# A change to a kernel

A Trainium2 kernel in raw Bass. Each change is traced through the code before it is run; then its result is given, and at the end why.

## The inputs

From the reference program:

~~~python
D_MODEL = 1024
BATCH = 1
SEQ = 512
DEPTH = 1
N_BRANCH = 4
BRANCH_WIDTH = D_MODEL // 4
HEAD_DIM = 64
N_HEADS_SB = BRANCH_WIDTH // HEAD_DIM
N_HEADS_FOX = BRANCH_WIDTH // HEAD_DIM
D_CONV_A = BRANCH_WIDTH
D_SB = N_HEADS_SB * HEAD_DIM
D_FOX = N_HEADS_FOX * HEAD_DIM
D_CONF = BRANCH_WIDTH
CONV_A_WIDTH = 3
CONF_WIDTH = 31
Q_BLOCK = 128
D_IN_PROJ = 3 * D_CONV_A + 3 * D_SB + 3 * D_FOX + N_HEADS_FOX + 2 * D_CONF
N_GROUPS = 4
EXPERTS_PER_GROUP = 8
N_EXPERTS = N_GROUPS * EXPERTS_PER_GROUP
TOP_K_IN_GROUP = 2
D_EXPERT = D_MODEL // 4
EPS = 1e-6
kernel_name = "hybrid_gated_mixers_hmoe"
_drawn_inputs = setup_inputs
def setup_inputs(seed: int = 0) -> dict:
    key = jax.random.key(seed)
    ks = jax.random.split(key, 24)
    f32 = jnp.float32
    def nrm(k, shape, fan_in):
        return jax.random.normal(k, shape, f32) * (fan_in ** -0.5)
    def gain(k, shape):
        return 1.0 + 0.02 * jax.random.normal(k, shape, f32)
    def small(k, shape):
        return 0.02 * jax.random.normal(k, shape, f32)
    return {
        "x": jax.random.normal(ks[0], (BATCH, SEQ, D_MODEL), f32),
        "mix_norm_g": gain(ks[1], (DEPTH, D_MODEL)),
        "w_in": nrm(ks[2], (DEPTH, D_MODEL, D_IN_PROJ), D_MODEL),
        "b_forget": jax.random.uniform(ks[3], (DEPTH, N_HEADS_FOX), f32, 1.0, 5.0),
        "conv_a_w": nrm(ks[4], (DEPTH, CONV_A_WIDTH, D_CONV_A), CONV_A_WIDTH),
        "conf_dw_w": nrm(ks[5], (DEPTH, CONF_WIDTH, D_CONF), CONF_WIDTH),
        "conf_dw_b": small(ks[6], (DEPTH, D_CONF)),
        "conf_ln_g": gain(ks[7], (DEPTH, D_CONF)),
        "conf_ln_b": small(ks[8], (DEPTH, D_CONF)),
        "w_branch": nrm(ks[9], (DEPTH, N_BRANCH, BRANCH_WIDTH, D_MODEL), BRANCH_WIDTH),
        "w_gate": nrm(ks[10], (DEPTH, N_BRANCH, D_MODEL, D_MODEL), D_MODEL),
        "b_gate": small(ks[11], (DEPTH, N_BRANCH, D_MODEL)),
        "w_out": nrm(ks[12], (DEPTH, D_MODEL, D_MODEL), D_MODEL),
        "ffn_norm_g": gain(ks[13], (DEPTH, D_MODEL)),
        "w_router_group": nrm(ks[14], (DEPTH, D_MODEL, N_GROUPS), D_MODEL),
        "w_router_expert": nrm(ks[15], (DEPTH, D_MODEL, N_GROUPS, EXPERTS_PER_GROUP), D_MODEL),
        "w_expert_gate": nrm(ks[16], (DEPTH, N_EXPERTS, D_MODEL, D_EXPERT), D_MODEL),
        "w_expert_up": nrm(ks[17], (DEPTH, N_EXPERTS, D_MODEL, D_EXPERT), D_MODEL),
        "w_expert_down": nrm(ks[18], (DEPTH, N_EXPERTS, D_EXPERT, D_MODEL), D_EXPERT),
        "final_norm_g": gain(ks[19], (D_MODEL,)),
    }
def setup_inputs(seed=0):
    import zlib
    import numpy as np
    out = dict(_drawn_inputs(seed))
    spreads = {}
    factors = {'conf_dw_b': 2.875,
     'conf_ln_g': 4.015,
     'conf_ln_b': 11.432,
     'b_gate': 5.959,
     'final_norm_g': 7.978,
     'ffn_norm_g': 3.2}
    for name, (base, spread) in spreads.items():
        noise = np.random.default_rng([zlib.crc32(name.encode()), seed]).standard_normal(out[name].shape)
        drawn = base * np.exp(spread * noise) if base else spread * noise
        out[name] = __import__('jax').numpy.asarray(drawn.astype(out[name].dtype))
    for name, factor in factors.items():
        out[name] = (out[name] * factor).astype(out[name].dtype)
    return out
~~~

## The kernel

This version passes the check below. Parts that the changes do not touch are left out, as marked.

~~~python
from contextlib import ExitStack
import numpy as np
import concourse.bass as bass
from concourse import mybir
from concourse.alu_op_type import AluOpType as ALU
ACT = mybir.ActivationFunctionType
AX = mybir.AxisListType
F32 = mybir.dt.float32
F32R = mybir.dt.float32r
BF16 = mybir.dt.bfloat16
I32 = mybir.dt.int32
class Steps:
    def __init__(self, eng, sem):
        self.eng, self.sem, self.n = eng, sem, 0
    def mark(self, ins):
        ins.then_inc(self.sem, 1)
        self.n += 1
        return self.n
    def done(self, n=None):
        self.eng.wait_ge(self.sem, self.n if n is None else n)
    def link(self, ins):
        self.mark(ins)
        self.done()
def hybrid_trunk(nc, x, mix_norm_g, w_in, b_forget, conv_a_w, conf_dw_w, conf_dw_b, conf_ln_g,
                 conf_ln_b, w_branch, w_gate, b_gate, w_out, ffn_norm_g, w_router_group,
                 w_router_expert, w_expert_gate, w_expert_up, w_expert_down, final_norm_g, out):
    P = 128
    T, D = x.shape[1], x.shape[2]
    NT = T // P
    KC = D // P
    NB = w_branch.shape[1]
    BW = w_branch.shape[2]
    BJ = BW // P
    NH = b_forget.shape[1]
    HD = BW // NH
    NE = w_expert_gate.shape[1]
# ... lines 37 to 68 left out
    xn_dram = nc.dram_tensor("xn_dram", (T, D), F32, kind="Internal").ap()
    y_dram = nc.dram_tensor("y_dram", (2 * T, D), F32, kind="Internal").ap()
    main = ExitStack()
    with main:
        def region():
            return ExitStack()
        def sb(ctx, name, shape, dt=F32):
            return ctx.enter_context(nc.sbuf_tensor(name, [P] + list(shape), dt))
        def sem(name):
# ... lines 78 to 84 stand in the diff
        maskb = sb(main, "maskb", [P], BF16)
        strictb = sb(main, "strictb", [P], BF16)
        oneb = sb(main, "oneb", [P], BF16)
        eps = sb(main, "eps", [1])
        stat = sb(main, "stat", [3, NT])
        gmix = sb(main, "gmix", [KC])
        NROW = CA_W + CF_W + 3
        ch = sb(main, "ch", [BJ, NROW])
# ... lines 93 to 98 left out
        wr = sb(main, "wr", [KC, NG + NE])
        gffn_t = sb(main, "gffn_t", [KC])
        sq_part = sb(main, "sq_part", [NT, CG])
        cw = sb(main, "cw", [2, NT])
        SLOT = P // 2
        NPAIR = NE // 2
        slots = sb(main, "slots", [NPAIR + 1], I32)
        toks = sb(main, "toks", [NPAIR + 1], I32)
# ... lines 107 to 112 stand in the diff
        causal_r = sb(main, "causal_r", [T], F32R)
        dq = sb(main, "dq", [NT, NH])
        small = sb(main, "small", [2, 5])
        mix = region()
        yh = sb(mix, "yh", [NB, BJ, T], F32R)
        yl = sb(mix, "yl", [NB, BJ, T], F32R)
        first = region()
        junk = sb(first, "junk", [D])
# ... lines 121 to 132 left out
        dcum = sb(mix, "dcum", [NH, T])
# ... lines 134 to 157 left out
        moe = region()
        UNIT_E = KC * FE
        NU = 16
        ring_d = sb(moe, "ring_d", [4, UNIT_E])
        x2 = sb(moe, "x2", [NT, D])
        ring_a = sb(moe, "ring_a", [2, UNIT_E])
        xg = sb(moe, "xg", [2, D])
# ... lines 165 to 182 left out
        ro = sb(moe, "ro", [2, NT, NE])
        rv = sb(moe, "rv", [NT, 2, NE], F32R)
        rs = sb(moe, "rs", [14, NT])
        rc = sb(moe, "rc", [5, NE])
        rank = sb(moe, "rank", [NT, 2])
        rmask = sb(moe, "rmask", [NT, NE], BF16)
        gfin = sb(moe, "gfin", [D])
        hot = sb(moe, "hot", [NT, 2, P], F32R)
        xT = sb(moe, "xT", [KC, P])
        act_g = sb(moe, "act_g", [FE])
# ... lines 193 to 198 stand in the diff
        S = {name: sem(name) for name in (
            "pool_step act_step dve_step consts small_in tabs_ready x0 x1 x2s x3 sq_done root xn_ready "
            "xt_psum xt_hi xt_ready raw0 raw1 br0 br1 hi_ready split_ready unit_used "
            "tabs_psum free_p0 free_p1 "
            "ln_in ln_mean ln_cent ln_sq ln_var ln_root ln_norm ln_act y_ready ya ya_hi ya_split bf_in ff_abs ff_ln "
            "fbc_ready dc_psum dc_out dq_psum dq_out "
            "z_psum sp_min sp_ln sp_max sp_mask acc_done w_exp w_mask o_hi o_split wv_done "
# ... lines 206 to 220 stand in the diff
            n = UNIT_OF[name]
            eng.wait_ge(proj_free[n % 2], 2 * (n // 2 + 1))
        STEPS = NH * NT
# ... lines 224 to 238 left out
            return h // per, (h % per) * HD
        BR0 = 4
# ... lines 241 to 258 stand in the diff
            for t in range(NT):
                sp_e.dma_start(xt[:, t, :], x_v[t]).then_inc(x_in[t], 16)
# ... lines 261 to 268 left out
            sp_e.dma_start(bf[:, :], b_forget.to_broadcast([P, NH])).then_inc(S["bf_in"], 16)
# ... lines 270 to 284 left out
            def load_expert(w, kind, e, c=0):
                slot, n = ring_at(c, w)
                src = (eg_v, eu_v, ed_v)[kind]
# ... lines 288 to 302 stand in the diff
                    s = (GATE0 + cg) % 2
                    sp_e.wait_ge(S["split_ready"], g * CG + LOOP0 + cg - 1)
# ... lines 305 to 307 left out
                                   w_branch_v[g, :, :, cg * UC:(cg + 1) * UC]).then_inc(br_full[s], 16)
                    if (g > 1 or cg >= 2) and early < EARLY:
# ... lines 310 to 315 stand in the diff
            sp_e.wait_ge(S["split_ready"], OUT0 - 1)
            halves = (raw_full[s], br_full[s])
            for n in range(2):
                c = slice(n * KC // 2, (n + 1) * KC // 2)
                sp_e.dma_start(raw[:, s, n * KC // 2 * UC:(n + 1) * KC // 2 * UC].rearrange("p (c n) -> p c n", c=KC // 2),
                               w_out_v[:, c, 0:UC]).then_inc(halves[n], 16)
# ... lines 322 to 328 left out
            for t in range(NT):
                sp_e.wait_ge(S["xn2_scaled"], t + 1)
                sp_e.dma_start(xn_dram[t * P:(t + 1) * P, :], xn2[:, t, :]).then_inc(S["xn_out"], 16)
            for w in range(AFTER_GATES + 1, AFTER_OUT):
                load_unit_no(w)
            sp_e.dma_start(gfin[:, :], final_norm_g.rearrange("(o d) -> o d", o=1).to_broadcast([P, D])).then_inc(S["gfin_in"], 16)
            sp_e.wait_ge(S["lg_ps"], 1)
            load_unit_no(AFTER_OUT)
# ... lines 337 to 372 stand in the diff
        def _(pool):
            st = Steps(pool, S["pool_step"])
            def select(t, cols, op, fill_v, base, step, mult, view=None):
                ap = t[:, 0:cols] if view is None else view
                return pool.affine_select(out=ap, in_=ap, compare_op=op, fill=fill_v, base=base,
                                          pattern=[[step, cols]], channel_multiplier=mult)
            for t, v in ((ident, 0.0), (causal, 1.0), (neg_tri, -1.0), (neg_one, -1.0), (avg, 1.0 / BW),
                         (maskb, 0.0), (strictb, 1.0), (oneb, 1.0), (eps, EPS)):
# ... lines 381 to 385 left out
            st.mark(pool.iota(row_no[:, :, :], pattern=[[2 * P, NT], [1, 2]], base=-UNUSED, channel_multiplier=2,
                              allow_small_or_imprecise_dtypes=True))
# ... lines 388 to 395 left out
            pool.sem_inc(S["consts"], 1)
# ... lines 397 to 399 left out
            for j in range(BJ):
                st.link(pool.tensor_scalar(axb[:, j, :], ca[:, j, 0:T], ch[:, j, 0:1], None, ALU.mult))
                for i in range(1, CA_W):
                    st.link(pool.tensor_scalar(gs[:, i % 2, :], ca[:, j, i:i + T], ch[:, j, i:i + 1], None, ALU.mult))
                    st.link(pool.tensor_tensor(axb[:, j, :], axb[:, j, :], gs[:, i % 2, :], ALU.add))
                pool.tensor_tensor(axb[:, j, :], axb[:, j, :], ab[:, j, :], ALU.mult).then_inc(S["ya"], 1)
            for j in range(BJ):
                pool.wait_ge(S["ya_hi"], j + 1)
                pool.tensor_tensor(yl[:, 0, j, :], axb[:, j, :], yh[:, 0, j, :].bitcast(F32), ALU.subtract).then_inc(S["ya_split"], 1)
            for n in range(STEPS):
                h, kt, q0 = stick_step(n)
                pool.wait_ge(S["sp_max"], n + 1)
# ... lines 412 to 417 stand in the diff
            last_token = pool.to_reg(T - 1)
# ... lines 419 to 467 stand in the diff
            def split_hi(u, n):
                s = u % 2
# ... lines 470 to 474 left out
                act.activation(wh[:, s, 0:n], raw[:, s, 0:n], ACT.Copy).then_inc(S["hi_ready"], 1)
            act.preload_act_table(ACT.Sqrt)
            for t in range(NT):
                act.wait_ge(x_in[t], 16)
                act.activation(junk[:, :], xt[:, t, :], ACT.Square, accum_out=stat[:, 0, t:t + 1]).then_inc(S["sq_done"], 1)
                act.wait_ge(S["sq_done"], t + 1)
                if t == 0:
                    act.wait_ge(S["consts"], 1)
                act.activation(stat[:, 1, t:t + 1], stat[:, 0, t:t + 1], ACT.Sqrt, bias=eps[:, 0:1], scale=1.0 / D).then_inc(S["root"], 1)
            act.wait_ge(S["g_in"], 32)
            for c in range(KC):
                act.wait_ge(S["xt_psum"], c + 1)
                act.activation(xh[:, c, :], bank[(c + 4) % 8][:, :], ACT.Copy, scale=gmix[:, c:c + 1]).then_inc(S["xt_hi"], 1)
# ... lines 488 to 490 left out
            def x_hi_part(k, part):
# ... lines 492 to 500 left out
                act.activation(wh[:, s, part_of], raw[:, s, part_of], ACT.Copy).then_inc(S["hi_ready" if part else "hi_part"], 1)
            split_hi(1, KC * PROJ[1][2])
            for u, (name, _, cols) in enumerate(PROJ):
# ... lines 504 to 506 left out
                if name in ("u", "ax", "ab", "sk", "fk"):
                    dst = {"u": cu[:, :, CF_W - 1:], "ax": axb, "ab": ab, "sk": k_s, "fk": k_f}[name]
                    for j in range(BJ):
                        act.activation(dst[:, j, :], pair[j][:, :], ACT.Copy).then_inc(free, 1)
# ... lines 511 to 513 left out
                elif name in ("sq", "fq"):
                    for j in range(BJ):
                        act.activation({"sq": q_s, "fq": q_f}[name][:, j, :], pair[j][:, :], ACT.Copy, scale=SCALE).then_inc(free, 1)
                elif name == "sv":
                    for j in range(2):
                        act.activation(sv[:, 2 * j:2 * j + 2, :], pair[j][:, :].rearrange("p (t n) -> p t n", t=2), ACT.Copy).then_inc(free, 1)
                elif name == "fv":
                    for t in range(NT):
                        ins = act.activation(fv[:, t, :], bank[4 + t][:, 0:BW], ACT.Copy)
# ... lines 523 to 557 left out
            for n in range(STEPS + 1):
                if n < STEPS:
# ... lines 560 to 565 left out
                    act.activation(gs[:, n % 2, :], bank[6 + n % 2][:, :], ACT.Identity, scale=-1.0,
                                   bias=bg_neg[:, g * KC + d:g * KC + d + 1]).then_inc(S["xg_neg"], 1)
# ... lines 568 to 572 left out
                    act.activation(lg[:, 0:m], lg[:, 0:m], ACT.Exp, bias=small[:, n % 2, 2:3],
                                   accum_out=small[:, n % 2, 3:4]).then_inc(S["l_exp"], 1)
# ... lines 575 to 578 left out
                    k, part = (n + 3) // 2, (n + 1) % 2
# ... lines 580 to 602 left out
            def gate_sigmoid(g, cg):
                for m in range(2):
# ... lines 605 to 607 left out
                    act.activation(gs[:, m, :], bank[m][:, :], ACT.Sigmoid,
                                   bias=bg[:, bass.ds(d, 1)]).then_inc(S["gate_mul"], 1)
            def gate_hi(g, cg):
# ... lines 611 to 614 left out
                act.activation(wh[:, s, :], raw[:, s, :], ACT.Copy).then_inc(S["hi_ready"], 1)
            act.wait_ge(S["xb_ps"], STEPS)
            act.wait_ge(S["xg_free"], STEPS)
# ... lines 618 to 622 left out
            for c in range(KC):
                act.wait_ge(S["h_add"], 2 * KC - (KC - 1 - c))
                act.activation(xh[:, c, :], hsum[:, c, :], ACT.Copy).then_inc(S["h_hi"], 1)
            def squares(cg):
                act.wait_ge(S["x2_ready"], 2 * (cg + 1))
                for t in range(NT):
                    if NT * cg + t >= 2:
                        act.wait_ge(S["sq2"], NT * cg + t - 1)
                    act.activation(bank[7][:, t % 2 * UC:(t % 2 + 1) * UC], x2[:, t, cg * UC:(cg + 1) * UC], ACT.Square,
                                   accum_out=sq_part[:, t, cg:cg + 1]).then_inc(S["sq2"], 1)
            def router_input(cg):
                c = 2 * cg
                act.wait_ge(S["xt2_ps"], c + 1)
                act.activation(xt2[:, c % 4, :], bank[4][:, :], ACT.Copy).then_inc(S["xt2_a"], 1)
# ... lines 637 to 645 left out
            act.activation(stat[:, 1, :], stat[:, 0, :], ACT.Sqrt, bias=eps[:, 0:1], scale=1.0 / D).then_inc(S["root2"], 1)
            router_input(CG - 1)
            act.wait_ge(S["recip2"], 1)
            for t in range(NT):
                act.activation(xn2[:, t, :], x2[:, t, :], ACT.Copy, scale=stat[:, 2, t:t + 1]).then_inc(S["xn2_scaled"], 1)
            act.wait_ge(S["lg_d"], 1)
            act.activation(rg[:, 3, :, :], rg[:, 2, :, :], ACT.Exp).then_inc(S["lg_act"], 1)
            act.wait_ge(S["lg_e"], 1)
# ... lines 654 to 670 stand in the diff
            with act.If(most > SLOT):
# ... lines 672 to 686 stand in the diff
            def stt(out_, a, s, b, o0, o1):
                return dve.scalar_tensor_tensor(out=out_, in0=a, scalar=s, in1=b, op0=o0, op1=o1)
            def lo(dst, src, hi):
                return dve.tensor_tensor(dst, src, hi.bitcast(F32), ALU.subtract)
# ... lines 691 to 694 left out
            def residual(cg):
                if cg == 0:
                    dve.wait_ge(S["x2_in"], 16 * NT)
                for b in range(2):
                    dve.wait_ge(S["out_ps"], 2 * cg + b + 1)
                    cols = slice(cg * UC, (cg + 1) * UC)
                    dve.tensor_tensor(x2[:, 2 * b:2 * b + 2, cols], x2[:, 2 * b:2 * b + 2, cols],
                                      bank[2 * (cg % 2) + b][:, :].rearrange("p (t n) -> p t n", t=2), ALU.add).then_inc(S["x2_ready"], 1)
# ... lines 703 to 706 left out
            for t in range(NT):
                dve.wait_ge(S["root"], t + 1)
                st.link(dve.reciprocal(stat[:, 2, t:t + 1], stat[:, 1, t:t + 1]))
                dve.tensor_scalar(xt[:, t, :], xt[:, t, :], stat[:, 2, t:t + 1], None, ALU.mult).then_inc(S["xn_ready"], 1)
            for c in range(KC):
                dve.wait_ge(S["xt_hi"], c + 1)
                stt(xl[:, c, :], bank[(c + 4) % 8][:, :], gmix[:, c:c + 1], xh[:, c, :].bitcast(F32), ALU.mult, ALU.subtract).then_inc(S["xt_ready"], 1)
# ... lines 714 to 716 left out
            def x_lo_part(k, part):
                s = (GATE0 + k) % 2
                dve.wait_ge(S["hi_ready" if part else "hi_part"], (GATE0 if part else 0) + k + 1)
                part_of = slice(part * HALF, (part + 1) * HALF)
                ins = lo(wl[:, s, part_of], raw[:, s, part_of], wh[:, s, part_of])
                if part:
                    ins.then_inc(S["split_ready"], 1)
# ... lines 724 to 745 left out
            for u, (name, _, cols) in enumerate(PROJ):
# ... lines 747 to 773 left out
                if name == "sk":
# ... lines 775 to 778 left out
                    for h in range(NH):
                        for n in range(2):
                            ins = dve.tensor_copy(fbc[n][:, h, :, :], ff_parts[:, n, :, h:h + 1].bitcast(F32).to_broadcast([P, NT, P]))
# ... lines 782 to 802 left out
            for n in range(STEPS + 1):
                if n < STEPS:
# ... lines 805 to 831 left out
                    k, part = (n + 3) // 2, (n + 1) % 2
# ... lines 833 to 916 left out
            def slot_hits():
                for t in range(NT):
                    for j in range(2):
                        ins = dve.tensor_scalar(hot[:, t, j, :], slot_no[:, :], rank[:, t, j:j + 1], None, ALU.is_equal)
                ins.then_inc(S["hot_ready"], 1)
            def slot_columns(n):
                table = bank[7][:, 256:256 + NE].rearrange("p (e h) -> p h e", h=2)
                for h in range(2):
                    half = slice(h * SLOT, (h + 1) * SLOT)
                    dve.tensor_scalar(slots[half, 0:NPAIR], table[half, h, :], float(UNUSED), None, ALU.add).then_inc(S["slots_in"], 1)
                dve.wait_ge(S["slots_in"], n)
                dve.tensor_scalar(toks[:, 0:NPAIR], slots[:, 0:NPAIR], 1, None, ALU.arith_shift_right).then_inc(S["idx_ready"], 1)
            slot_hits()
            dve.wait_ge(S["slot_ps"], 1)
            slot_columns(2)
            def x_out(E, b):
                dve.wait_ge(S["xt_ps"], E * 2 + (b + 1))
                dve.tensor_tensor(xT[:, 4 * b:4 * b + 4, :], bank[b][:, :].rearrange("p (c s) -> p c s", s=P),
                                  gffn_p[:, 4 * b:4 * b + 4].unsqueeze(2).to_broadcast([P, 4, P]), ALU.mult).then_inc(S["xe"], 1)
# ... lines 936 to 948 left out
            def overflow_column():
                dve.wait_ge(S["slot_ps"], 2)
                st.link(dve.tensor_tensor(rc[:, 1, :], bank[7][:, 256:256 + NE], rc[:, 3, :], ALU.mult))
                st.link(dve.reduce_sum(rs[:, 13, 0:1], rc[:, 1, :], AX.X))
                dve.tensor_scalar(slots[:, NPAIR:NPAIR + 1], rs[:, 13, 0:1], float(UNUSED), None, ALU.add).then_inc(S["slots_in"], 1)
                dve.wait_ge(S["slots_in"], 3)
                dve.tensor_scalar(toks[:, NPAIR:NPAIR + 1], slots[:, NPAIR:NPAIR + 1], 1, None, ALU.arith_shift_right).then_inc(S["over_ready"], 1)
            def combine_weights():
                dve.wait_ge(S["lg_act"], 1)
                st.link(dve.reduce_sum(rs[:, 6, :], rg[:, 3, :, :], AX.X))
                st.link(dve.reciprocal(rs[:, 7, :], rs[:, 6, :]))
                dve.wait_ge(S["lg_act"], 2)
                st.link(dve.tensor_scalar(rs[:, 8, :], rs[:, 5, :], 1.0, None, ALU.add))
# ... lines 962 to 989 stand in the diff
            most = dve.value_load(flag[0:1, 0:1], min_val=0, max_val=T)
# ... lines 991 to 1017 stand in the diff
                seq = []
                for lh, ll, rh, rlo in pairs:
                    seq += [(lh, rh), (lh, rlo), (ll, rh)]
                for n, (a, b) in enumerate(seq):
# ... lines 1022 to 1247 left out
            for t in range(NT):
                for t2 in range(t + 1):
                    nc.tensor.matmul(bank[7][:, t * NE:(t + 1) * NE], strictb[:, :] if t2 == t else oneb[:, :], rmask[:, t2, :], start=t2 == 0, stop=t2 == t)
            for t in range(NT):
                last = nc.tensor.matmul(bank[7][:, NT * NE:(NT + 1) * NE], oneb[:, :], rmask[:, t, :], start=t == 0, stop=t == NT - 1)
            last.then_inc(S["rank_ps"], 1)
            def slot_products():
# ... lines 1255 to 1262 stand in the diff
                    if k % 4 == 3:
# ... lines 1264 to 1276 stand in the diff
                    w_u = [loaded(h, 1).rearrange("p (c f) -> p c f", f=FE) for h in halves]
                    for k in range(KC):
                        if k % 4 == 0:
                            pe.wait_ge(S["xe"], E * 2 + (k // 4 + 1))
                        for m, w in enumerate((w_g, w_u)):
                            for h in halves:
                                half = slice(h * SLOT, (h + 1) * SLOT)
# ... lines 1284 to 1292 stand in the diff
                    for m in range(FE // P):
                        last = nc.tensor.transpose(bank[4][:, m * P:(m + 1) * P], hid[:, :].rearrange("p (n m) -> p m n", m=FE // P)[:, m, :], ident[:, :])
# ... lines 1295 to 1301 stand in the diff
                        for m in range(FE // P):
                            for h in halves:
                                half = slice(h * SLOT, (h + 1) * SLOT)
                                last = nc.tensor.matmul(bank[5 + b][half, :], hidT[:, m, half], w_d[h][:, m, b * T:(b + 1) * T],
                                                        start=m == 0, stop=m == FE // P - 1)
                        last.then_inc(S["y_ps"], 1)
            pe.wait_ge(S["hot_ready"], 1)
# ... lines 1309 to 1311 left out
            most = pe.value_load(flag[0:1, 0:1], min_val=0, max_val=T)
            with pe.If(most > SLOT):
                with pe.Fori(1, PASSES) as c:
# ... lines 1315 to 1320 stand in the diff
def kernel(**inputs):
    import concourse.bacc as _bacc
# ... lines 1323 to 1334 left out
~~~

## The check

Each version is built for the chip and then run in the instruction-level simulator with its race detector on. The run must end, and the outputs must be finite and agree with the reference within bounds. A version can fail by a data race, a semaphore race, a deadlock, NaN or inf, wrong values, a read of memory that it has not written, or a refusal by the build. The simulator fills memory that was never written with NaN and refuses most reads of bytes that still belong to an earlier tile.

## Change 1, to the kernel above

~~~diff
--- before.py
+++ after.py
@@ -78,7 +78,10 @@
             return main.enter_context(nc.semaphore(name))
         ident = sb(main, "ident", [P])
         identb = sb(main, "identb", [P], BF16)
-        causal = sb(main, "causal", [T])
+        early = region()
+        causal = sb(early, "causal", [T])
+        early.close()
+        tok_no = sb(main, "tok_no", [T])
         neg_tri = sb(main, "neg_tri", [P])
         neg_one = sb(main, "neg_one", [P])
         avg = sb(main, "avg", [P])
@@ -107,6 +110,9 @@
         flag = sb(main, "flag", [1], I32)
         fullest = sb(main, "fullest", [1], I32)
         gffn_p = sb(main, "gffn_p", [KC])
+        w_last = sb(main, "w_last", [1])
+        tok_last = sb(main, "tok_last", [1])
+        rvw = sb(main, "rvw", [NT, 2, 2])
         bg_neg = sb(main, "bg_neg", [NB * KC])
         ff = sb(main, "ff", [4, NT, NH])
         ff_parts = sb(main, "ff_parts", [2, NT, NH], F32R)
@@ -193,6 +199,9 @@
         hid = sb(moe, "hid", [FE])
         hidT = sb(moe, "hidT", [FE // P, P])
         ye = sb(moe, "ye", [2, D])
+        pick = sb(moe, "pick", [T], F32R)
+        yeh = sb(moe, "yeh", [D], F32R)
+        yel = sb(moe, "yel", [D], F32R)
         moe.close()
         yt = ring_d[:, :, :].rearrange("p s n -> p (s n)").rearrange("p (t j n) -> p t j n", t=NT, j=2)
         bank = [main.enter_context(nc.psum_tensor(f"bank{i}", [P, T], F32)) for i in range(8)]
@@ -206,15 +215,15 @@
             "l_psum l_max l_bias l_exp l_norm pt_psum pt_out fo_psum fo_hi fo_split "
             "hi_part xg_ps xg_neg xg_min xg_ln xg_max xg_exp xb_ps xg_free gate_ps br_ps gate_free gate_mul h_add h_hi h_split out_ps x2_in x2_ready "
             "g_in wr_in sq2 root2 xn_out xt2_ps xt2_a xt2_b lg_ps sq2_sum recip2 gfin_in wr_ready slots_in flag_ready lg_act lg_d lg_e m_ready rank_ps "
-            "hot_ready slot_ps idx_ready over_ready xn2_scaled rank_ready turns gf0 gf1 xt_ps xe gu_done silu hid_r "
+            "hot_ready slot_ps idx_ready over_ready xn2_scaled rank_ready turns gf0 gf1 w_in w_ps pick_ready y_hi y_lo y_zero xt_ps xe gu_done silu hid_r "
             "ht_ps ht_out y_ps y_a y_b sc0 sc1 er0 er1 er2 er3 er4 er5 er6 er7 er8 er9 er10 er11 er12 er13 er14 er15 "
-            "yq0 yq1 yq2 yq3 fin_scaled recip3 fin_last comb sq3 root3 fin out_done").split()}
+            "c_ps fin_last comb comb_in out_done").split()}
         x_in = [S["x0"], S["x1"], S["x2s"], S["x3"]]
         raw_full, br_full = [S["raw0"], S["raw1"]], [S["br0"], S["br1"]]
         proj_free = [S["free_p0"], S["free_p1"]]
         ring_full = [S[f"er{n}"] for n in range(NU)]
         g_full, scattered = [S["gf0"], S["gf1"]], [S["sc0"], S["sc1"]]
-        y_in = [[x_in[n], S[f"yq{n}"]] for n in range(NT)]
+        y_in = x_in
         N_SMALL = 16 * 7
         UNIT_OF = {name: n for n, (name, _, _) in enumerate(PROJ)}
         def evacuated(eng, name):
@@ -241,18 +250,33 @@
         UPE = 3
         UPP = 2 * UPE
         PASSES = T // SLOT
+        OVER = 7
+        LAST = NPAIR
         UNITS0 = NPAIR * UPP + UPE
-        POOL_TILES = NT // 2
-        def turn_no(c, p):
-            return p if isinstance(c, int) else c * NPAIR + (p + 1)
+        LAST_BANKS = ((0, 1), (2, 3), (5, 6), (4, 7))
+        def turn_no(c, i):
+            return i if isinstance(c, int) else c * NPAIR + (i + 1)
+        def pair_at(c, i):
+            if not isinstance(c, int) or i < OVER:
+                return i
+            return None if i == OVER else i - 1
         def ring_at(c, w):
             if isinstance(c, int):
                 return w % NU, w // NU + 1
             return (UNITS0 + w) % NU, c * (NPAIR * UPP // NU) + ((UNITS0 + w) // NU + 1 - NPAIR * UPP // NU)
-        def unit_no(p, half, kind):
-            if p == NPAIR:
-                return p * UPP + kind
-            return p * UPP + (2 * half + kind if kind < 2 else 4 + half)
+        def unit_no(c, i, half, kind):
+            if isinstance(c, int) and i == OVER:
+                return i * UPP + kind
+            first = i * UPP - (UPE if isinstance(c, int) and i > OVER else 0)
+            return first + (2 * half + kind if kind < 2 else 4 + half)
+        def units_of(c):
+            found = []
+            for i in range(NPAIR + 1 if isinstance(c, int) else NPAIR):
+                if pair_at(c, i) is None:
+                    found += [(i, kind, None) for kind in range(UPE)]
+                else:
+                    found += [(i, kind, 2 * pair_at(c, i) + half) for half, kind in ((0, 0), (0, 1), (1, 0), (1, 1), (0, 2), (1, 2))]
+            return found
         block = main.enter_context(nc.Block())
         @block.sync
         def _(sp_e):
@@ -288,15 +312,14 @@
                 view = src[e] if isinstance(e, int) else src[bass.ds(e, 1)].rearrange("o p n -> (o p) n")
                 sp_e.dma_start(raw_slots[slot], view).then_inc(ring_full[slot], 16)
             def load_unit_no(w, c=0):
-                p, k = w // UPP, w % UPP
-                half, kind = (k // 2, k % 2) if k < 4 else (k - 4, 2)
-                load_expert(w, kind, 2 * p + half, c)
+                i, kind, e = units_of(c)[w]
+                load_expert(w, kind, e, c)
             def wait_reuse(c, w):
-                p, k = (w - NU) // UPP, (w - NU) % UPP
-                if k < 4:
-                    sp_e.wait_ge(S["gu_done"], turn_no(c, p) + 1)
+                i, kind, e = units_of(c)[w - NU]
+                if kind < 2:
+                    sp_e.wait_ge(S["gu_done"], turn_no(c, i) + 1)
                 else:
-                    sp_e.wait_ge(S["y_ps"], turn_no(c, p) * 2 + 2)
+                    sp_e.wait_ge(S["y_ps"], turn_no(c, i) * 2 + 2)
             early = 0
             for g in range(1, NB - 1):
                 for cg in range(CG):
@@ -310,6 +333,7 @@
                         sp_e.wait_ge(S["fo_psum"], STEPS)
                         load_unit_no(early)
                         early += 1
+            sp_e.wait_ge(S["y_zero"], 16 * 2 * NT)
             for t in range(NT):
                 sp_e.dma_start(x2[:, t, :], x_v[t]).then_inc(S["x2_in"], 16)
             s = OUT0 % 2
@@ -337,36 +361,40 @@
             sp_e.wait_ge(S["xn_out"], 16 * NT)
             for w in range(AFTER_OUT + 1, NU):
                 load_unit_no(w)
-            for w in range(NU, NPAIR * UPP):
+            over_unit = unit_no(0, OVER, 0, 0)
+            for w in range(NU, UNITS0):
+                if w == over_unit:
+                    sp_e.wait_ge(S["over_ready"], 1)
+                    e_over = sp_e.value_load(fullest[0:1, 0:1], min_val=0, max_val=NE - 1)
                 wait_reuse(0, w)
-                load_unit_no(w)
-            sp_e.wait_ge(S["over_ready"], 1)
-            e_over = sp_e.value_load(fullest[0:1, 0:1], min_val=0, max_val=NE - 1)
-            for k in range(UPE):
-                wait_reuse(0, NPAIR * UPP + k)
-                load_expert(NPAIR * UPP + k, k, e_over)
+                if over_unit <= w < over_unit + UPE:
+                    load_expert(w, w - over_unit, e_over)
+                else:
+                    load_unit_no(w)
+            y_v = y_dram.rearrange("(t p j) d -> t p j d", p=P, j=2)
+            def load_results():
+                for t in range(NT):
+                    for j in range(2):
+                        sp_e.dma_start(yt[:, t, j, :], y_v[t, :, j, :]).then_inc(y_in[t], 16)
+            for s in range(2):
+                sp_e.wait_ge(scattered[s], 16 * (NPAIR // 2))
+            load_results()
             sp_e.wait_ge(S["flag_ready"], 1)
             most = sp_e.value_load(flag[0:1, 0:1], min_val=0, max_val=T)
             with sp_e.If(most > SLOT):
                 with sp_e.Fori(1, PASSES) as c:
                     sp_e.wait_ge(S["y_ps"], c * (2 * NPAIR) + 2)
+                    sp_e.wait_ge(S["comb_in"], 2 * NT)
                     for w in range(NPAIR * UPP):
                         if w >= NU:
                             wait_reuse(c, w)
                         load_unit_no(w, c)
                 for s in range(2):
-                    sp_e.wait_ge(scattered[s], 16 * (NPAIR // 2 * PASSES + 1 - s))
-            for s in range(2):
-                sp_e.wait_ge(scattered[s], 16 * (NPAIR // 2 + 1 - s))
-            y_v = y_dram.rearrange("(t p j) d -> t p j d", p=P, j=2)
+                    sp_e.wait_ge(scattered[s], 16 * (NPAIR // 2 * PASSES))
+                sp_e.wait_ge(S["comb_in"], 2 * NT)
+                load_results()
             for t in range(NT):
-                for j in range(2):
-                    sp_e.dma_start(yt[:, t, j, :], y_v[t, :, j, :]).then_inc(y_in[t][j], 16)
-            for t in range(NT):
-                if t < POOL_TILES:
-                    sp_e.wait_ge(S["fin"], t + 1)
-                else:
-                    sp_e.wait_ge(S["fin_last"], t + 1 - POOL_TILES)
+                sp_e.wait_ge(S["fin_last"], t + 1)
                 sp_e.dma_start(out_v[t], yt[:, t, 0, :]).then_inc(S["out_done"], 16)
             sp_e.wait_ge(S["out_done"], 16 * NT)
         @block.gpsimd
@@ -412,6 +440,11 @@
                 select(None, P, ALU.is_gt, 0.0, 0, 1, -1, view=sp[:, kt, q0:q0 + P]).then_inc(S["sp_mask"], 1)
                 pool.wait_ge(S["w_exp"], n + 1)
                 select(None, P, ALU.is_gt, 0.0, 0, 1, -1, view=wts[:, q0:q0 + P]).then_inc(S["w_mask"], 1)
+            pool.wait_ge(S["fo_psum"], STEPS)
+            st.mark(pool.iota(tok_no[:, :], pattern=[[1, T]], base=0, channel_multiplier=0, allow_small_or_imprecise_dtypes=True))
+            st.link(pool.memset(dcum[:, 0:2, :], 0.0))
+            for n in range(2 * NT):
+                pool.dma_start(y_dram[n * P:(n + 1) * P, :], dcum[:, 0:2, :].rearrange("p h t -> p (h t)")).then_inc(S["y_zero"], 16)
             pool.wait_ge(S["h_split"], KC)
             st.link(pool.memset(xg[:, :, :], 0.0))
             pool.wait_ge(S["xn_out"], 16 * NT)
@@ -419,49 +452,51 @@
             last_row = pool.to_reg(2 * T - 1)
             def turn():
                 pool.sem_inc(S["turns"], 1)
-            def rows_of(p):
-                return P if p < NPAIR else SLOT
-            def gather(p, s):
-                n = rows_of(p)
-                pool.indirect_dma_start(out=xg[0:n, s, :], out_offset=None, in_=xn_dram[:, :],
-                                        in_offset=bass.IndirectOffsetOnAxis(ap=toks[0:n, p:p + 1], axis=0),
+            def rows_of(c, i):
+                return slice(0, SLOT if pair_at(c, i) is None else P)
+            def column_of(c, i):
+                p = pair_at(c, i)
+                return slice(NPAIR, NPAIR + 1) if p is None else slice(p, p + 1)
+            def gather(c, i, s):
+                n, p = rows_of(c, i), column_of(c, i)
+                pool.indirect_dma_start(out=xg[n, s, :], out_offset=None, in_=xn_dram[:, :],
+                                        in_offset=bass.IndirectOffsetOnAxis(ap=toks[n, p], axis=0),
                                         bounds_check=last_token, oob_is_err=False).then_inc(g_full[s], 16)
-            def scatter(p, s):
-                n = rows_of(p)
-                pool.indirect_dma_start(out=y_dram[:, :], out_offset=bass.IndirectOffsetOnAxis(ap=slots[0:n, p:p + 1], axis=0),
-                                        in_=ye[0:n, s, :], in_offset=None, bounds_check=last_row,
+            def scatter(c, i, s):
+                n, p = rows_of(c, i), column_of(c, i)
+                pool.indirect_dma_start(out=y_dram[:, :], out_offset=bass.IndirectOffsetOnAxis(ap=slots[n, p], axis=0),
+                                        in_=ye[n, s, :], in_offset=None, bounds_check=last_row,
                                         oob_is_err=False).then_inc(scattered[s], 16)
             def expert_pass(c):
                 first = c if isinstance(c, int) else 1
-                last = NPAIR + 1 if isinstance(c, int) else NPAIR
+                turns = NPAIR + 1 if isinstance(c, int) else NPAIR
                 pool.wait_ge(S["idx_ready"], c + 1)
                 turn()
-                for p in range(2):
-                    gather(p, (p + first) % 2)
-                for p in range(last):
-                    E, s = turn_no(c, p), (p + first) % 2
-                    if p + 2 < last:
-                        if p + 2 == NPAIR:
+                for i in range(2):
+                    gather(c, i, (i + first) % 2)
+                for i in range(turns):
+                    E, s = turn_no(c, i), (i + first) % 2
+                    if i + 2 < turns:
+                        if pair_at(c, i + 2) is None:
                             pool.wait_ge(S["over_ready"], 1)
                         pool.wait_ge(S["xt_ps"], E * 2 + 2)
                         turn()
-                        gather(p + 2, s)
-                    pool.wait_ge(S["y_a"], E + 1)
-                    turn()
-                    pool.wait_ge(S["y_b"], E + 1)
-                    turn()
-                    scatter(p, s)
+                        gather(c, i + 2, s)
+                    if isinstance(c, int) and i == 0:
+                        pool.wait_ge(S["y_zero"], 16 * 2 * NT)
+                        turn()
+                    if not (isinstance(c, int) and i == LAST):
+                        pool.wait_ge(S["y_a"], E + 1)
+                        turn()
+                        pool.wait_ge(S["y_b"], E + 1)
+                        turn()
+                        scatter(c, i, s)
             expert_pass(0)
             pool.wait_ge(S["flag_ready"], 1)
             most = pool.value_load(flag[0:1, 0:1], min_val=0, max_val=T)
             with pool.If(most > SLOT):
                 with pool.Fori(1, PASSES) as c:
                     expert_pass(c)
-            for t in range(POOL_TILES):
-                pool.wait_ge(S["fin_scaled"], t + 1)
-                if t == 0:
-                    pool.wait_ge(S["gfin_in"], 16)
-                pool.tensor_tensor(yt[:, t, 0, :], yt[:, t, 0, :], gfin[:, :], ALU.mult).then_inc(S["fin"], 1)
         @block.scalar
         def _(act):
             st = Steps(act, S["act_step"])
@@ -654,17 +689,22 @@
             act.activation(rs[:, 5, :], rs[:, 4, :], ACT.Exp).then_inc(S["lg_act"], 1)
             def expert_pass(c):
                 first = c if isinstance(c, int) else 1
-                for p in range(NPAIR + 1 if isinstance(c, int) else NPAIR):
-                    E, s = turn_no(c, p), (p + first) % 2
+                for i in range(NPAIR + 1 if isinstance(c, int) else NPAIR):
+                    E, s = turn_no(c, i), (i + first) % 2
                     act.wait_ge(S["gu_done"], E + 1)
                     act.activation(act_g[:, :], bank[2][:, 0:FE], ACT.Silu).then_inc(S["silu"], 1)
                     act.wait_ge(S["ht_ps"], E + 1)
                     act.activation(hidT[:, :, :], bank[4][:, 0:FE].rearrange("p (m s) -> p m s", s=P), ACT.Copy).then_inc(S["ht_out"], 1)
-                    if not isinstance(c, int) or p >= 2:
-                        n = p // 2 * 16 if isinstance(c, int) else c * (NPAIR // 2 * 16) + (p + 1) // 2 * 16
-                        act.wait_ge(scattered[s], n)
-                    act.wait_ge(S["y_ps"], E * 2 + 1)
-                    act.activation(ye[:, s, 0:T], bank[5][:, :], ACT.Copy).then_inc(S["y_a"], 1)
+                    if isinstance(c, int) and i == LAST:
+                        for b in range(2):
+                            act.wait_ge(S["y_ps"], E * 2 + b + 1)
+                            act.activation(yeh[:, b * T:(b + 1) * T], bank[5 + b][:, :], ACT.Copy, scale=w_last[:, 0:1]).then_inc(S["y_hi"], 1)
+                        act.sem_inc(S["y_a"], 1)
+                    else:
+                        if not isinstance(c, int) or i >= 2:
+                            act.wait_ge(scattered[s], c * (NPAIR // 2 * 16) + i // 2 * 16)
+                        act.wait_ge(S["y_ps"], E * 2 + 1)
+                        act.activation(ye[:, s, 0:T], bank[5][:, :], ACT.Copy).then_inc(S["y_a"], 1)
             expert_pass(0)
             act.wait_ge(S["flag_ready"], 1)
             most = act.value_load(flag[0:1, 0:1], min_val=0, max_val=T)
@@ -672,15 +712,11 @@
                 with act.Fori(1, PASSES) as c:
                     expert_pass(c)
             act.preload_act_table(ACT.Sqrt)
-            for t in range(NT + 1):
-                if t < NT:
-                    act.wait_ge(S["comb"], t + 1)
-                    act.activation(yt[:, t, 0, :], x2[:, t, :], ACT.Square, accum_out=stat[:, 0, t:t + 1]).then_inc(S["sq3"], 1)
-                    act.wait_ge(S["sq3"], t + 1)
-                    act.activation(stat[:, 1, t:t + 1], stat[:, 0, t:t + 1], ACT.Sqrt, bias=eps[:, 0:1], scale=1.0 / D).then_inc(S["root3"], 1)
-                if 1 <= t <= POOL_TILES:
-                    act.wait_ge(S["recip3"], t)
-                    act.activation(yt[:, t - 1, 0, :], x2[:, t - 1, :], ACT.Copy, scale=stat[:, 2, t - 1:t]).then_inc(S["fin_scaled"], 1)
+            for t in range(NT):
+                act.wait_ge(S["comb"], t + 1)
+                act.activation(yt[:, t, 1, :], yt[:, t, 0, :], ACT.Square, accum_out=stat[:, 0, t:t + 1]).then_inc(S["sq_done"], 1)
+                act.wait_ge(S["sq_done"], NT + t + 1)
+                act.activation(stat[:, 1, t:t + 1], stat[:, 0, t:t + 1], ACT.Sqrt, bias=eps[:, 0:1], scale=1.0 / D).then_inc(S["root"], 1)
         @block.vector
         def _(dve):
             st = Steps(dve, S["dve_step"])
@@ -962,28 +998,55 @@
                 st.link(dve.reciprocal(rs[:, 9, :], rs[:, 8, :]))
                 st.link(dve.tensor_tensor(cw[:, 0, :], rs[:, 9, :], rs[:, 7, :], ALU.mult))
                 st.link(dve.tensor_tensor(cw[:, 1, :], cw[:, 0, :], rs[:, 5, :], ALU.mult))
+                for j in range(2):
+                    ins = dve.tensor_tensor(rvw[:, :, j, :], ro[:, j, :, NE - 2:NE], cw[:, j, :].unsqueeze(2).to_broadcast([P, NT, 2]), ALU.mult)
+                    ins.then_inc(S["w_in"], 1)
+            def last_pair_weights():
+                dve.wait_ge(S["w_ps"], 1)
+                for h in range(2):
+                    half = slice(h * SLOT, (h + 1) * SLOT)
+                    st.mark(dve.tensor_copy(w_last[half, :], bank[7][half, 320 + h:321 + h]))
+            def last_pair_rows():
+                st.link(dve.tensor_copy(tok_last[:, :], toks[:, NPAIR - 1:NPAIR]))
+                dve.tensor_scalar(pick[:, :], tok_no[:, :], tok_last[:, 0:1], None, ALU.is_equal).then_inc(S["pick_ready"], 1)
+            def gather_results(n):
+                for t in range(NT):
+                    dve.wait_ge(y_in[t], 16 + 32 * n)
+                    for j, b in enumerate((x2[:, t, :], yt[:, t, 0, :])):
+                        stt(yt[:, t, 0, :], yt[:, t, j, :], cw[:, j, t:t + 1], b, ALU.mult, ALU.add).then_inc(S["comb_in"], 1)
+                        dve.wait_ge(S["comb_in"], 2 * NT * (n - 1) + 2 * t + j + 1)
             def expert_pass(c):
                 first = c if isinstance(c, int) else 1
-                last = NPAIR + 1 if isinstance(c, int) else NPAIR
+                turns = NPAIR + 1 if isinstance(c, int) else NPAIR
                 for b in range(2):
                     x_out(turn_no(c, 0), b)
-                for p in range(last):
-                    E, s = turn_no(c, p), (p + first) % 2
-                    if isinstance(c, int) and p == 0:
+                for i in range(turns):
+                    E, s = turn_no(c, i), (i + first) % 2
+                    if isinstance(c, int) and i == 0:
+                        combine_weights()
+                    if isinstance(c, int) and i == 1:
+                        last_pair_weights()
                         overflow_hits()
-                        combine_weights()
-                    if isinstance(c, int) and p == 1:
+                    if isinstance(c, int) and i == 2:
                         overflow_column()
+                        last_pair_rows()
                     dve.wait_ge(S["silu"], E + 1)
                     dve.tensor_tensor(hid[:, :], act_g[:, :], bank[2][:, FE:2 * FE], ALU.mult).then_inc(S["hid_r"], 1)
-                    if p + 1 < last:
+                    if i + 1 < turns:
                         for b in range(2):
                             x_out(E + 1, b)
-                    if not isinstance(c, int) or p >= 2:
-                        n = p // 2 * 16 if isinstance(c, int) else c * (NPAIR // 2 * 16) + (p + 1) // 2 * 16
-                        dve.wait_ge(scattered[s], n)
-                    dve.wait_ge(S["y_ps"], E * 2 + 2)
-                    dve.tensor_copy(ye[:, s, T:2 * T], bank[6][:, :]).then_inc(S["y_b"], 1)
+                    if isinstance(c, int) and i == LAST:
+                        gather_results(1)
+                        for b in range(2):
+                            dve.wait_ge(S["y_hi"], b + 1)
+                            stt(yel[:, b * T:(b + 1) * T], bank[5 + b][:, :], w_last[:, 0:1], yeh[:, b * T:(b + 1) * T].bitcast(F32),
+                                ALU.mult, ALU.subtract).then_inc(S["y_lo"], 1)
+                        dve.sem_inc(S["y_b"], 1)
+                    else:
+                        if not isinstance(c, int) or i >= 2:
+                            dve.wait_ge(scattered[s], c * (NPAIR // 2 * 16) + i // 2 * 16)
+                        dve.wait_ge(S["y_ps"], E * 2 + 2)
+                        dve.tensor_copy(ye[:, s, T:2 * T], bank[6][:, :]).then_inc(S["y_b"], 1)
             dve.wait_ge(S["g_in"], 32)
             expert_pass(0)
             dve.wait_ge(S["flag_ready"], 1)
@@ -991,27 +1054,26 @@
             with dve.If(most > SLOT):
                 with dve.Fori(1, PASSES) as c:
                     for s in range(2):
-                        dve.wait_ge(scattered[s], c * (NPAIR // 2 * 16) + 16 * (1 - s))
+                        dve.wait_ge(scattered[s], c * (NPAIR // 2 * 16))
                     slot_hits()
                     dve.wait_ge(S["slot_ps"], c + 2)
                     slot_columns(c * 2 + 3)
                     expert_pass(c)
                     dve.tensor_scalar(rank[:, :, :], rank[:, :, :], float(-SLOT), None, ALU.add).then_inc(S["rank_ready"], 1)
                     dve.wait_ge(S["rank_ready"], c)
+                gather_results(2)
             dve.wait_ge(S["gfin_in"], 16)
             for t in range(NT + 1):
                 if t < NT:
-                    dve.wait_ge(y_in[t][0], 32)
-                    st.link(stt(x2[:, t, :], yt[:, t, 0, :], cw[:, 0, t:t + 1], x2[:, t, :], ALU.mult, ALU.add))
-                    dve.wait_ge(y_in[t][1], 16)
-                    stt(x2[:, t, :], yt[:, t, 1, :], cw[:, 1, t:t + 1], x2[:, t, :], ALU.mult, ALU.add).then_inc(S["comb"], 1)
+                    dve.wait_ge(S["c_ps"], t + 1)
+                    for b in range(2):
+                        ins = dve.tensor_tensor(yt[:, t, 0, b * T:(b + 1) * T], yt[:, t, 0, b * T:(b + 1) * T], bank[LAST_BANKS[t][b]][:, :], ALU.add)
+                    ins.then_inc(S["comb"], 1)
                 if t >= 1:
                     u = t - 1
-                    dve.wait_ge(S["root3"], t)
-                    dve.reciprocal(stat[:, 2, u:u + 1], stat[:, 1, u:u + 1]).then_inc(S["recip3"], 1)
-                    if u >= POOL_TILES:
-                        dve.wait_ge(S["recip3"], t)
-                        stt(yt[:, u, 0, :], x2[:, u, :], stat[:, 2, u:u + 1], gfin[:, :], ALU.mult, ALU.mult).then_inc(S["fin_last"], 1)
+                    dve.wait_ge(S["root"], NT + t)
+                    st.link(dve.reciprocal(stat[:, 2, u:u + 1], stat[:, 1, u:u + 1]))
+                    stt(yt[:, u, 0, :], yt[:, u, 0, :], stat[:, 2, u:u + 1], gfin[:, :], ALU.mult, ALU.mult).then_inc(S["fin_last"], 1)
         @block.tensor
         def _(pe):
             def passes(dst, pairs, start=True, stop=True):
@@ -1255,8 +1317,14 @@
                 for n in range(2 * NT):
                     last = nc.tensor.matmul(bank[7][:, 256:256 + NE], hot[:, n // 2, n % 2, :], rv[:, n // 2, n % 2, :], start=n == 0, stop=n == 2 * NT - 1)
                 last.then_inc(S["slot_ps"], 1)
-            def x_transposes(c, p, s):
-                pe.wait_ge(g_full[s], (p // 2 + 1) * 16 if isinstance(c, int) else c * (NPAIR // 2 * 16) + ((p + 1) // 2 + 1) * 16)
+            def weight_products():
+                pe.wait_ge(S["w_in"], 2)
+                for n in range(2 * NT):
+                    last = nc.tensor.matmul(bank[7][:, 320:322], hot[:, n // 2, n % 2, :].bitcast(F32), rvw[:, n // 2, n % 2, :],
+                                            start=n == 0, stop=n == 2 * NT - 1)
+                last.then_inc(S["w_ps"], 1)
+            def x_transposes(c, i, s):
+                pe.wait_ge(g_full[s], (i // 2 + 1) * 16 if isinstance(c, int) else c * (NPAIR // 2 * 16) + ((i + 1) // 2 + 1) * 16)
                 for k in range(KC):
                     last = nc.tensor.transpose(bank[k // 4][:, (k % 4) * P:(k % 4 + 1) * P],
                                                xg[:, s, :].rearrange("p (n c) -> p c n", c=KC)[:, k, :], ident[:, :])
@@ -1264,13 +1332,13 @@
                         last.then_inc(S["xt_ps"], 1)
             def expert_pass(c):
                 first = c if isinstance(c, int) else 1
-                last_p = NPAIR + 1 if isinstance(c, int) else NPAIR
+                turns = NPAIR + 1 if isinstance(c, int) else NPAIR
                 x_transposes(c, 0, first % 2)
-                for p in range(last_p):
-                    E = turn_no(c, p)
-                    halves = range(2 if p < NPAIR else 1)
+                for i in range(turns):
+                    E = turn_no(c, i)
+                    halves = range(1 if pair_at(c, i) is None else 2)
                     def loaded(half, kind):
-                        slot, n = ring_at(c, unit_no(p, half, kind))
+                        slot, n = ring_at(c, unit_no(c, i, half, kind))
                         pe.wait_ge(ring_full[slot], n * 16)
                         return raw_slots[slot]
                     w_g = [loaded(h, 0).rearrange("p (c f) -> p c f", f=FE) for h in halves]
@@ -1284,9 +1352,11 @@
                                 last = nc.tensor.matmul(bank[2][half, m * FE:(m + 1) * FE], xT[:, k, half], w[h][:, k, :],
                                                         start=k == 0 and m == 0, stop=k == KC - 1, skip_group_check=True)
                     last.then_inc(S["gu_done"], 1)
-                    if p + 1 < last_p:
-                        x_transposes(c, p + 1, (p + 1 + first) % 2)
-                    if isinstance(c, int) and p == 0:
+                    if i + 1 < turns:
+                        x_transposes(c, i + 1, (i + 1 + first) % 2)
+                    if isinstance(c, int) and i == 0:
+                        weight_products()
+                    if isinstance(c, int) and i == 1:
                         pe.wait_ge(S["hot_ready"], 2)
                         slot_products()
                     pe.wait_ge(S["hid_r"], E + 1)
@@ -1295,7 +1365,7 @@
                     last.then_inc(S["ht_ps"], 1)
                     w_d = [loaded(h, 2).rearrange("p (m n) -> p m n", m=FE // P) for h in halves]
                     pe.wait_ge(S["ht_out"], E + 1)
-                    if not isinstance(c, int) or p >= 1:
+                    if not isinstance(c, int) or i >= 1:
                         pe.wait_ge(S["y_a"], E)
                         pe.wait_ge(S["y_b"], E)
                     for b in range(2):
@@ -1315,6 +1385,15 @@
                     pe.wait_ge(S["hot_ready"], c + 2)
                     slot_products()
                     expert_pass(c)
+            pe.wait_ge(S["pick_ready"], 1)
+            pe.wait_ge(S["y_hi"], 2)
+            for t in range(NT):
+                for b in range(2):
+                    if t == 0:
+                        pe.wait_ge(S["y_lo"], b + 1)
+                    for n, part in enumerate((yeh, yel)):
+                        last = nc.tensor.matmul(bank[LAST_BANKS[t][b]][:, :], pick[:, t * P:(t + 1) * P], part[:, b * T:(b + 1) * T], start=n == 0, stop=n == 1)
+                last.then_inc(S["c_ps"], 1)
 _INS = ["x", "mix_norm_g", "w_in", "b_forget", "conv_a_w", "conf_dw_w", "conf_dw_b", "conf_ln_g", "conf_ln_b",
         "w_branch", "w_gate", "b_gate", "w_out", "ffn_norm_g", "w_router_group", "w_router_expert",
         "w_expert_gate", "w_expert_up", "w_expert_down", "final_norm_g"]
~~~

### Trace

**Step 1. Hunks in order.**
- `causal` moves to a closed region and `tok_no` is allocated next.
- Small tiles `w_last`, `tok_last`, `rvw`; moe tiles `pick` (2 KiB), `yeh`, `yel` (4 KiB each).
- Nine semaphores go, eight come; `y_in = x_in`.
- The overflow turn moves to index 7, so the last turn is 16; unit helpers are rewritten.
- Sync: `y_zero` wait before x2, reordered loads, `load_results`.
- Pool: `tok_no`, zeroing of `y_dram` through `dcum`, no scatter for turn 16, final multiply removed.
- Scalar: `yeh` in turn 16; the tail reuses `sq_done` and `root`.
- Vector: weights, `pick`, `gather_results`, `yel`, final add from PSUM.
- Tensor: `weight_products` into bank 7 columns 320:322, final products over `LAST_BANKS`.

**Step 2. `causal` and `tok_no`.** Both are 2048 bytes at one address. Does the iota overwrite a live `causal`? It follows `pool.wait_ge(S["fo_psum"], STEPS)`, after the last attention product. The printed lines show `causal` only in setup, beside a separate `causal_r`; other readers are left out. `st.link(memset)` waits for both marks, so `tok_no` is complete before the pool gathers that the vector engine later depends on.

**Step 3. Zeroing.** `dcum[:, 0:2, :]` is 2*512 = 1024 floats, one row of D. Eight DMAs cover 1024 = 2T rows and give 128 on `y_zero`. At turn 0 the pool waits 128 before the first scatter, and sync waits 128 before x2. The last reader of `dcum` precedes the last `fo_psum`. Could the early expert loads land on `dcum`, since they wait only for `fo_psum`? `ring_d` is 32768 bytes, exactly `yh` plus `yl`, so it is not under `dcum`; most of the other ring addresses are left out and nothing printed shows an overlap.

**Step 4. Units.** UPP = 6, UPE = 3, UNITS0 = 99. Turn 6 has units 36..41, turn 7 has 42..44, turn 8 starts at 8*6-3 = 45, turn 16 at 93. `units_of(0)` lists the same order. For w = 42 the reused unit is 26, turn 4 kind 0 in the list, since 24 + 2 is (half 1, kind 0): `gu_done >= 5`. Sync also waits `over_ready`, incremented at vector turn 2, whose units 12..17 do not depend on 42. For w = 98, unit 82 is turn 14 kind 1, `gu_done >= 15`. No cycle.

**Step 5. Gather and scatter counts.** Turns 0..15 scatter, eight per slot, giving 128 each. Scalar turn 2 waits 16, turn 15 waits 112; both equal the earlier scatters of that slot. Gathers are nine for slot 0 and eight for slot 1; turn 16 waits 144. A Fori pass with c = 1, i = 1 waits 128+32 = 160 = 144+16. The counts agree. Turn 7 scatters only rows 0:64; upper rows of banks 2, 5 and 6 hold older written data and are not sent.

**Step 6. Weights.** `combine_weights` runs at vector turn 0 and increments `w_in` twice, inside the loop. Tensor turn 0 waits 2 before reading `hot`, then `w_ps`. Could `overflow_hits` overwrite `hot` too soon? `last_pair_weights` waits `w_ps` first. The new `start` in bank 7 clears written bits, not data, over the bank, as the Trainium skill's PSUM page states, and `slot_columns(2)` has already consumed the table. `slot_products` at turn 1 waits `hot_ready` 2, after the vector copies from bank 7. Shapes: `rvw[:, :, j, :]` is [P,4,2], and the stationary operand is bitcast to F32 to match. Columns 320 and 321 are experts 30 and 31, matching the two halves. The bodies of `overflow_hits` and the filling of `ro` are left out.

**Step 7. Rows.** `toks` column 15 is token number; copied to float and linked. `pick[s, token]` is one-hot. Unused slots carry a token number outside 0..511, so their rows are zero, and their weight is zero. A token present in both halves is summed. The vector engine's re-read of `toks` is ordered through `idx_ready`, gather, `g_full`, `xt_ps`.

**Step 8. Turn 16.** Tensor waits `y_a`, `y_b` >= 16, so earlier increments have landed before `y_ps` 33. Scalar reads bank 5 then 6, each after its own `y_ps`; vector reads bank 5 after `y_hi` 1 and bank 6 after `y_hi` 2. No two engines share a bank at once. Is `act.sem_inc(S["y_a"], 1)` dangerous? The PSUM page says a sequencer increment marks dispatch, not completion. Only an overflow pass waits on 17, and its products also wait `xe`, incremented by vector instructions behind `yel`, which waited on `y_hi` 2. The final products wait `y_hi` and `y_lo` directly. That suspicion dies there.

**Step 9. Results into `yt`.** `yt` is `ring_d`, four of sixteen ring slots. `load_results` starts once both `scattered` reach 128, while turn 16 may still read units 93..98, which sit in slots 13, 14, 15, 0, 1, 2. Is any of them in `ring_d`? The table `raw_slots` is left out. `ring_d` covers `yh` and `yl`, live until the gates end, so it cannot hold the early-loaded slots; the last slots are loaded after `xn_out`, a later phase than the one that frees `yh` and `yl`. That fits the middle slots, 3..12, last used by turns 14 and 15, whose `y_ps` precede the scatters. Not proved by printed lines, but nothing shows a clash.

**Step 10. Combination.** `x_in[t]` holds 16, then two DMAs make 48 = 16+32*1. `comb_in` runs 1..8, each wait equal to its increment. Without overflow this happens once; with it, sync waits `comb_in` 8 before refilling the ring, and the second load reaches 80. Vector turn 16 increments `hid_r` before `gather_results`, so tensor can proceed: no deadlock.

**Step 11. Final products.** Without overflow, banks 0,1 were last read before `xe`, 2 before `hid_r`, 4 before `ht_out`, 7 at turn 2, 5 and 6 before `y_lo` 2, which t = 0 waits for. Bank 3's users are long finished. Operands are all F32R, N = 512, one bank each. The vector add waits `c_ps` t+1 and works on banks that tensor has left. Square writes `yt[:, t, 1, :]` after `comb`; `sq_done` NT+t+1 and `root` NT+t continue the first-phase counts of 4. `fin_last` reaches 4 for the stores. The removed pool multiply leaves no wait on `fin` or `fin_scaled`; vector waits `gfin_in`.

**Step 12. Weighing.** Space grows by about 10 KiB in moe; the total cannot be formed. The counts, the bank orders without overflow and the arithmetic agree. The riskiest new access is the load into `yt` while turn 16 runs; what closes the printed part is `sp_e.wait_ge(scattered[s], 16 * (NPAIR // 2))`, with the slot table unseen. A data race there, or on `dcum`, is the leading alternative. The forecast is a pass.

Verdict before the run: it passes the check (chance of passing: 70 in 100).

### Result

The version passed the check.

## Why change 1 passed

A near version deadlocked:

~~~text
DeadlockException: Deadlock detected!
simulate(): machine quiescent with 22 timeline(s) still parked — deadlock:
  core 0 I-2311: parked on SemWait { wait: SyncWait { sync_type: semaphore, id: 251, ant_name: Some("comb"), wait_mode: sem_ge_imm, wait_value: Some(3), wait_reg: None }, receive_overhead_ns: 8 }
  core 0 I-3820: parked on SemWait { wait: SyncWait { sync_type: semaphore, id: 102, ant_name: Some("dve_step"), wait_mode: sem_ge_imm, wait_value: Some(199), wait_reg: None }, receive_overhead_ns: 7 }
[cut]
~~~

From that version to this one:

~~~diff
--- before.py
+++ after.py
@@ -385,5 +385,5 @@
                 with sp_e.Fori(1, PASSES) as c:
                     sp_e.wait_ge(S["y_ps"], c * (2 * NPAIR) + 2)
-                    sp_e.wait_ge(S["comb_in"], NT)
+                    sp_e.wait_ge(S["comb_in"], 2 * NT)
                     for w in range(NPAIR * UPP):
                         if w >= NU:
@@ -392,5 +392,5 @@
                 for s in range(2):
                     sp_e.wait_ge(scattered[s], 16 * (NPAIR // 2 * PASSES))
-                sp_e.wait_ge(S["comb_in"], NT)
+                sp_e.wait_ge(S["comb_in"], 2 * NT)
                 load_results()
             for t in range(NT):
@@ -1013,7 +1013,7 @@
                 for t in range(NT):
                     dve.wait_ge(y_in[t], 16 + 32 * n)
-                    st.link(stt(yt[:, t, 0, :], yt[:, t, 0, :], cw[:, 0, t:t + 1], x2[:, t, :], ALU.mult, ALU.add))
-                    st.link(stt(yt[:, t, 0, :], yt[:, t, 1, :], cw[:, 1, t:t + 1], yt[:, t, 0, :], ALU.mult, ALU.add))
-                    dve.sem_inc(S["comb_in"], 1)
+                    for j, b in enumerate((x2[:, t, :], yt[:, t, 0, :])):
+                        stt(yt[:, t, 0, :], yt[:, t, j, :], cw[:, j, t:t + 1], b, ALU.mult, ALU.add).then_inc(S["comb_in"], 1)
+                        dve.wait_ge(S["comb_in"], 2 * NT * (n - 1) + 2 * t + j + 1)
             def expert_pass(c):
                 first = c if isinstance(c, int) else 1
~~~

The easiest place to break was `gather_results`, emitted twice: once in turn 16 and once, as `gather_results(2)`, inside `with dve.If(most > SLOT)`. The rule comes from the code. `Steps.mark` raises `self.n` while the program is being written, but the semaphore rises only when the instruction runs.

The near version used two `st.link` per tile, so the copy in the branch added 2 * NT = 8 to `self.n`. With the branch skipped, the next common link, `st.link(dve.reciprocal(stat[:, 2, u:u + 1], ...))`, waits for eight increments that never come.

The message fits. I-3820, likely that link at t = 1, is parked on `dve_step` 199, where 191 could be reached. The vector loop had by then given `comb` twice, so I-2311, likely the scalar tail, is parked on `comb` 3. That the branch was skipped is inferred from this.

Here each `stt` increments `comb_in` itself, and `dve.wait_ge(S["comb_in"], 2 * NT * (n - 1) + 2 * t + j + 1)` names its value: 1 to 8, then 9 to 16. Every wait beyond 8 lies in the branch that makes the increments, and the `2 * NT` waits of sync match. The printed steps of the vector engine's `expert_pass` that use `st` run only for an integer `c`. The kernel before had tail links too, but no printed link in that branch. The overflow branch is not run.

On a chip. No chip run of this version is shown, and a pass in the simulator leaves that open.

The trace in hindsight. The forecast was right. Step 10 decided it: it counted `comb_in` from 1 to 8 with each wait equal to its increment, and separated the runs with and without overflow. It did not name the real hazard, a `Steps` count raised inside a branch that may be skipped, nor check that the tail's `st.link` counts only marks that run.



Step 9 rested on a guess about `raw_slots`, step 3 on unseen ring addresses and attention lines, step 7 on the left-out value of `UNUSED`, and step 6 on `overflow_hits` and `ro`. The pass settles these doubts for the path that ran; overflow passes stay not run.

To carry over. When a helper that uses a build-time step counter is also emitted inside a runtime `If`, check every later wait on that counter outside the branch against the increments made when the branch is skipped.
